# A change to a kernel

A Trainium2 kernel in Tile. Each change is traced through the code before it is run; then its result is given, and at the end why.

## The inputs

From the reference program:

~~~python
D_MODEL = 1024
BATCH = 1
SEQ = 128
DEPTH = 2
DEC_BATCH = 1
DEC_SEQ = 512
PAST_LEN = 128
GRID_W = 64
FNET_GROUPS = 4
FNET_GDIM = 64
FNET_WIDTH = FNET_GROUPS * FNET_GDIM
RET_HEADS = 6
RET_DK = 64
RET_DV = 64
HG_HEADS = 6
HG_DK = 64
HG_DV = 64
RET_WIDTH = RET_HEADS * RET_DV
HG_WIDTH = HG_HEADS * HG_DV
MIX_WIDTH = FNET_WIDTH + RET_WIDTH + HG_WIDTH
IN_SIZES = (FNET_WIDTH,
            RET_HEADS * RET_DK, RET_HEADS * RET_DK, RET_WIDTH, RET_WIDTH,
            HG_HEADS * HG_DK, HG_HEADS * HG_DK, HG_HEADS * HG_DK, HG_WIDTH, HG_WIDTH)
IN_WIDTH = sum(IN_SIZES)
D_FF = -(-(8 * D_MODEL) // (3 * 256)) * 256
CHUNK = 64
ROPE_BASE = 10000.0
LN_EPS = 1e-5
N_MOD = 6
ALPHA = (2 * DEPTH) ** 0.25
BETA = (8 * DEPTH) ** -0.25
kernel_name = "hybrid_fnet_retnet_hgrn2_diffusion_step"
_drawn_inputs = setup_inputs
def setup_inputs(seed: int = 0) -> dict:
    key = jax.random.key(seed)
    ks = jax.random.split(key, 17)
    f32 = jnp.float32
    def nrm(k, shape, s):
        return s * jax.random.normal(k, shape, f32)
    base_decay = np.log(-np.log(1.0 - 2.0 ** (-5.0 - np.arange(RET_HEADS))))
    return {
        "x_prompt": nrm(ks[0], (BATCH, SEQ, D_MODEL), 1.0),
        "x_sample": nrm(ks[1], (DEC_BATCH, DEC_SEQ, D_MODEL), 1.0),
        "c": nrm(ks[2], (DEC_BATCH, D_MODEL), 1.0),
        "state_ret": nrm(ks[3], (DEC_BATCH, DEPTH, 2, RET_HEADS, RET_DK, RET_DV), 0.5),
        "state_hgrn": nrm(ks[4], (DEC_BATCH, DEPTH, 2, HG_HEADS, HG_DK, HG_DV), 0.5),
        "c_ctx": nrm(ks[5], (D_MODEL,), 1.0),
        "w_mod": nrm(ks[6], (DEPTH, D_MODEL, N_MOD * D_MODEL), 0.5 * D_MODEL ** -0.5),
        "b_mod": nrm(ks[7], (DEPTH, N_MOD * D_MODEL), 0.02),
        "w_in": nrm(ks[8], (DEPTH, D_MODEL, IN_WIDTH), D_MODEL ** -0.5),
        "w_out": nrm(ks[9], (DEPTH, MIX_WIDTH, D_MODEL), BETA * MIX_WIDTH ** -0.5),
        "ret_log_decay": jnp.asarray(base_decay, f32) + nrm(ks[10], (DEPTH, 2, RET_HEADS), 0.05),
        "hg_lower_bound": nrm(ks[11], (2, DEPTH, HG_HEADS * HG_DK), 1.0),
        "ln_g": 1.0 + nrm(ks[12], (DEPTH, 2, D_MODEL), 0.02),
        "ln_b": nrm(ks[13], (DEPTH, 2, D_MODEL), 0.02),
        "w_gate": nrm(ks[14], (DEPTH, D_MODEL, D_FF), D_MODEL ** -0.5),
        "w_up": nrm(ks[15], (DEPTH, D_MODEL, D_FF), D_MODEL ** -0.5),
        "w_down": nrm(ks[16], (DEPTH, D_FF, D_MODEL), BETA * D_FF ** -0.5),
    }
def setup_inputs(seed=0):
    import zlib
    import numpy as np
    out = dict(_drawn_inputs(seed))
    spreads = {}
    factors = {'state_ret': 7.103, 'state_hgrn': 169.257}
    for name, (base, spread) in spreads.items():
        noise = np.random.default_rng([zlib.crc32(name.encode()), seed]).standard_normal(out[name].shape)
        drawn = base * np.exp(spread * noise) if base else spread * noise
        out[name] = __import__('jax').numpy.asarray(drawn.astype(out[name].dtype))
    for name, factor in factors.items():
        out[name] = (out[name] * factor).astype(out[name].dtype)
    return out
~~~

## The kernel

This version passes the check below. Parts that the changes do not touch are left out, as marked.

~~~python
from collections import deque
from contextlib import ExitStack
import concourse.bass as bass
import concourse.tile as tile
from concourse import mybir
from concourse._compat import with_exitstack
F32 = mybir.dt.float32
F32R = mybir.dt.float32r
BF16 = mybir.dt.bfloat16
U8 = mybir.dt.uint8
AF = mybir.ActivationFunctionType
ALU = mybir.AluOpType
L = 2
D = 1024
T = 640
NK = 8
NFF = 22
GROUPS = (((0, 4), (4, 4), (8, 4), (12, 4), (16, 6)), ((0, 4), (4, 4), (8, 4), (12, 4), (16, 6)))
ALPHA = float((2 * L) ** 0.25)
EPS = 1e-5
P = dict(pf=(0,), hf=0, hf4=2, vr0=1.0, vr=3.0, ew=5, lm=0, beg=12.0, dve=7.9, pace0=2.8, pace1=2.4, pace2=3.0, r=6.5, b=6.5, lev=2.4, v=6.1, hn=2.9, mixm=6.0, co=3.5, rco=4.0, rcs=3.0, norm=3.0)
HALVES = ((0, 256), (256, 384))
HH = (slice(0, 512), slice(512, 1024))
SWAP16 = [i ^ 16 for i in range(32)]
def pick(t2, p0, p1, off, dims):
    b = t2[p0:p1, 0:1]
    return bass.AP(b.tensor, b.offset + off, [list(list(b.ap)[0])] + [list(d) for d in dims])
class Slots:
    def __init__(self):
        self.rings, self.idle, self.held, self.size, self.n = {}, {}, {}, {}, 0
    def add(self, pool, kind, size, n, own=False):
        for i in range(n):
            self.rings[self.n] = (pool.ring(size, name=f"{kind}_{i}"), own)
            self.idle.setdefault(kind, deque()).append((self.n, self.n))
            self.n += 1
        self.size[kind] = size // 4
    def drop(self, *kinds):
        for kind in kinds:
            self.idle[kind] = deque(e for e in self.idle[kind] if not self.rings[e[1]][1])
    def lasting(self, kind):
        return [e for e in self.idle[kind] if not self.rings[e[1]][1]]
    def move(self, kind, to):
        e = self.lasting(kind)[0]
        self.idle[kind].remove(e)
        self.idle.setdefault(to, deque()).append(e)
        self.size[to] = self.size[kind]
    def view(self, kind, i, name, shape, dt):
        t = self.rings[i][0].tile([128, self.size[kind]], dt, name=name)
        n = 1
        for d in shape[1:]:
            n *= d
        v = t[:, 0:n]
        if len(shape) > 2:
            ax = "abcd"[:len(shape) - 1]
            v = v.rearrange(f"p ({' '.join(ax)}) -> p {' '.join(ax)}", **dict(zip(ax, shape[1:])))
        self.held[id(v)] = (kind, i, v)
        return v
    def get(self, kind, name, shape, dt=F32):
        assert self.idle[kind], f"no {kind} for {name}: {[n for n in self.names(kind)]}"
        return self.view(kind, self.idle[kind].popleft()[1], name, shape, dt)
    def names(self, kind):
        return [str(v.tensor.name) for k, i, v in self.held.values() if k == kind]
    def again(self, t, name, shape, dt=F32):
        kind, i, _ = self.held.pop(id(t))
        return self.view(kind, i, name, shape, dt)
    def rot(self, kind, name, shape, dt=F32):
        i = self.idle[kind].popleft()[1]
        self.idle[kind].append((self.n, i))
        v = self.view(kind, i, name, shape, dt)
        del self.held[id(v)]
        return v
    def free(self, *tiles):
        for t in tiles:
            kind, i, _ = self.held.pop(id(t))
            self.n += 1
            self.idle[kind].append((self.n, i))
    def oldest(self, kinds):
        return min((k for k in kinds if self.idle.get(k)), key=lambda k: self.idle[k][0])
    def can(self, **need):
        return all(sum(len(self.idle.get(c, ())) for c in (("wh", "vh") if k == "W" else (k,))) >= (n() if callable(n) else n)
                   for k, n in need.items())
class Order:
    def __init__(self):
        self.now = 0.0
        self.threads = []
    def pe(self, us):
        self.now += us
    def start(self, gen):
        self.threads.append([gen, 0.0, None])
# ... lines 90 to 103 left out
    def due(self, most=6):
        while most > 0 and self.step():
            most -= 1
    def finish(self):
        while self.threads:
            if not self.step():
                t = [th[1] for th in self.threads if th[1] > self.now]
                assert t, "threads wait for each other"
                self.now = min(t)
class Kernel:
    def __init__(self, ctx, tc, a, outs):
        self.tc, self.nc, self.a, self.outs = tc, tc.nc, a, outs
        nc = tc.nc
        PS = bass.MemoryType.PSUM
        self.const = ctx.enter_context(tc.tile_pool(name="const", bufs=1))
        self.wp = ctx.enter_context(tc.tile_pool(name="wp", bufs=1))
        self.actp = ctx.enter_context(tc.tile_pool(name="actp", bufs=1))
        self.psp = ctx.enter_context(tc.tile_pool(name="psp", bufs=8, space=PS))
        dram = ctx.enter_context(tc.tile_pool(name="dram", bufs=1, space=bass.MemoryType.DRAM))
# ... lines 123 to 129 left out
        self.xd = dram.tile([T, D], F32, name="xd")
        self.gd = dram.tile([L, 2, 2, D], F32, name="gd")
        c = self.const
        def load(name, shape, eng=nc.gpsimd):
            t = c.tile(list(shape), F32, name=name)
            eng.dma_start(t, a[name])
            return t
# ... lines 137 to 139 left out
        self.bonesr = c.tile([128, 128], F32R, name="bonesr")
# ... lines 141 to 146 left out
        self.mhalf = c.tile([128, 1], F32, name="mhalf")
        nc.vector.memset(self.mhalf, -0.5)
        self.epsc = c.tile([128, 1], F32, name="epsc")
        nc.vector.memset(self.epsc, EPS)
        self.jb = c.tile([128, 512], BF16, name="jb")
        self.modV = c.tile([128, L, 6, 2, NK], F32, name="modV")
        self.vT = c.tile([128, 32], F32, name="vT")
    def ps(self, name):
        return self.psp.tile([128, 512], F32, tag="ps", name=name, bufs=8)
    def ax(self, name, dt=F32R):
        return self.get("ax", name, (128, T), dt)
    def hts(self, name):
        return [self.actp.tile([128, NK, T], F32R, tag=f"hT{i}", name=f"{name}{i}", bufs=1) for i in range(2)]
    def split(self, raw, hi, lo, eng=None):
        self.nc.scalar.copy(hi, raw)
        (eng or self.nc.vector).tensor_tensor(lo, raw, hi.bitcast(F32), ALU.subtract)
    def loadw(self, src, kind=None, eng=None):
        kind = kind or self.mem.oldest(("wh", "vh"))[0]
        raw = self.mem.rot("wr", "wraw", (128, 1024))
        self.nc.sync.dma_start(raw, src)
        hi, lo = self.get(kind + "h", "whi", (128, 1024), F32R), self.get(kind + "l", "wlo", (128, 1024), F32R)
        self.split(raw, hi, lo, eng)
        return hi, lo
    def mm3(self, out, lh, ll, rh, rl, first, last):
        mm = self.nc.tensor.matmul
        mm(out, lh, rh, start=first, stop=False)
        mm(out, lh, rl, start=False, stop=False)
        mm(out, ll, rh, start=False, stop=last)
    def fm_half(self, w, hT, h, name):
        ps = self.ps(name)
        c0, n = HALVES[h]
        for k in range(NK):
            ks = slice(k * 128, (k + 1) * 128)
            self.mm3(ps[:, :n], w[0][:, ks], w[1][:, ks], hT[0][:, k, c0:c0 + n], hT[1][:, k, c0:c0 + n],
                     k == 0, k == NK - 1)
        return ps
    def silu_c(self, rp):
        nc = self.nc
        cvec = self.cvec
        cs = rp.tile([128, NK, 32], F32, name="cs")
        nc.vector.memset(cs, 0.0)
        csg = rp.tile([128, NK, 2], F32, name="csg")
        nc.scalar.activation(out=csg, in_=cvec, func=AF.Sigmoid)
        nc.vector.tensor_tensor(cs[:, :, 0:2], csg, cvec, ALU.mult)
        return cs
    def modulation0_k(self, ps, cs, wm, k):
        for j in range(4):
            c0 = 512 * (k % 2) + 128 * j
            self.nc.tensor.matmul(ps[32 * j:32 * j + 32, 0:128], cs[:, k, :], wm[:, c0:c0 + 128],
                                  start=(k == 0), stop=(k == NK - 1), tile_position=(0, 32 * j))
    def modulation0_rows(self, rp, ps):
        rows = rp.tile([128, 128], F32, tag="mrows", name="mrows", bufs=2)
        self.nc.vector.tensor_copy(rows, ps[:, 0:128])
        return rows
    def modulation0(self, rows, q):
        nc = self.nc
        pt = self.ps("modpt")
        nc.tensor.transpose(pt[:, 0:128], rows, self.ident)
        ks = slice(2 * q, 2 * q + 2)
        for w in range(2):
            src = pt[:, 0:128].rearrange("p (w b s) -> p w s b", w=2, b=2)[:, w, 0:2, :]
            nc.vector.tensor_tensor(self.modV[:, 0, w, :, ks], src,
                                    self.bmf[:, 0, w, ks].unsqueeze(1).to_broadcast([128, 2, 2]), ALU.add)
        v = self.modV[:, 0, 1, :, ks]
        nc.vector.tensor_scalar(v, v, 1.0, None, ALU.add)
    def modulation(self, l, which, pace, dve):
# ... lines 213 to 218 left out
        acc = self.const.tile([128, 6, 2, 2, NK], F32, name="acc", tag="acc", bufs=1)
        ahead, tails = deque(), deque()
        def load(h, n, k):
            wt = again(wts.popleft(), "wm", (128, 512))
            wts.append(wt)
            r0 = (which[n] * NK + k) * 128
            keep(nc.sync.dma_start(wt, self.a["w_modT"][l, r0:r0 + 128, h * 512:(h + 1) * 512]))
            ahead.append((h, n, k, wt))
        def finish_tails(left):
            while len(tails) > left:
                t, d = tails.popleft()
                keep(nc.scalar.activation(out=t, in_=t, func=AF.Copy, accum_out=d))
        for h in range(2):
            for s in range(2):
                csb[s] = again(csb[s], "csb", (128, 512))
                nc.sync.dma_start(csb[s], self.a["crow"][s, h * 512:(h + 1) * 512].unsqueeze(0).to_broadcast([128, 512]))
                if dve:
                    j = again(wts.popleft(), "junk", (128, 512))
# ... lines 237 to 259 left out
        for n, w in enumerate(which):
            v = self.modV[:, l, w] if w not in (2, 5) else acc[:, n, 0]
            nc.vector.tensor_tensor(v, acc[:, n, 0], acc[:, n, 1], ALU.add)
            nc.vector.tensor_tensor(v, v, self.bmf[:, l, w].unsqueeze(1).to_broadcast([128, 2, NK]), ALU.add)
            if w in (1, 4):
                nc.vector.tensor_scalar(v, v, 1.0, None, ALU.add)
# ... lines 266 to 272 left out
    def ln_rs(self, sp, st):
        nc = self.nc
        ag = sp.tile([128, 2], F32, tag="bnag", name="bnag", bufs=2)
        nc.vector.bn_aggr(ag, st)
        ve = sp.tile([128, 1], F32, tag="bnve", name="bnve", bufs=2)
        nc.gpsimd.tensor_scalar(ve, ag[:, 1:2], EPS, None, ALU.add)
        rs = sp.tile([128, 1], F32, tag="bnrs", name="bnrs", bufs=2)
        nc.gpsimd.tensor_tensor(rs, ve, self.mhalf, ALU.pow)
        return ag, rs
    def ln_scale(self, sp, st):
        ag, rs = self.ln_rs(sp, st)
        nm = sp.tile([128, 1], F32, tag="bnnm", name="bnnm", bufs=2)
        self.nc.vector.tensor_scalar(nm, ag[:, 0:1], rs, -1.0, ALU.mult, ALU.mult)
        return rs, nm
    def stats(self, sp):
        return sp.tile([128, 2, 6], F32, tag="bnst", name="bnst", bufs=4)
    def norm(self, sp, x, st):
        nc = self.nc
        rs, nm = self.ln_scale(sp, st)
        xn = sp.tile([128, D], F32, tag="y", name="xn", bufs=2)
        for h in range(2):
            nc.scalar.activation(out=xn[:, HH[h]], in_=x[:, HH[h]], func=AF.Identity, scale=rs, bias=nm)
        return xn
    def norm_T(self, sp, l, which, t, xn, hT, fast, parts=((0, 4), (4, 4))):
        nc = self.nc
        s = 1 if t == 4 else 0
        for k0, n in parts:
            pt = self.ps("lnT")
            for kk in range(n):
                k = k0 + kk
                nc.tensor.transpose(pt[:, kk * 128:(kk + 1) * 128], xn[:, k * 128:(k + 1) * 128], self.ident)
            hf = sp.tile([128, n, 128], F32, tag="hf", name="hf", bufs=2)
            for kk in range(n):
# ... lines 306 to 312 left out
            hs = hT[0][:, k0:k0 + n, t * 128:(t + 1) * 128]
            nc.scalar.copy(hs, hf)
            (nc.vector if fast else nc.gpsimd).tensor_tensor(hT[1][:, k0:k0 + n, t * 128:(t + 1) * 128], hf,
                                                             hs.bitcast(F32), ALU.subtract)
    def unit(self, fn, needs=(), us=2.6, mem=None):
        self.units.append((fn, tuple(needs), us, mem or {}))
    def have(self, *keys):
        return all(self.at.get(k, 1e18) <= self.o.now for k in keys)
    def mark(self, key, us=0.0):
        self.at[key] = self.o.now + us
    def run_units(self, ahead=6):
        o = self.o
        while self.units:
            o.due()
            for i, (fn, needs, us, mem) in enumerate(self.units[:ahead]):
                if self.have(*needs) and self.can(**mem):
                    del self.units[i]
                    fn()
                    o.pe(us)
                    break
            else:
# ... lines 334 to 336 left out
    def tm_weights(self, l, g):
        return [self.loadw(self.a["w_tm"][l, g, j]) for j in range(2)]
    def tm_part(self, ps, t, ws, hT, half):
        for k in range(4 * half, 4 * half + 4):
            wh, wl = ws[half]
            ks = slice((k % 4) * 256, (k % 4 + 1) * 256)
            ts = slice(t * 128, (t + 1) * 128)
            self.mm3(ps[:, 0:256], hT[0][:, k, ts], hT[1][:, k, ts], wh[:, ks], wl[:, ks], k == 0, k == NK - 1)
    def tm_unit(self, l, g, t, ws, hT):
        ps = self.ps("tps")
        for half in range(2):
            self.tm_part(ps, t, ws, hT, half)
        if g == 3:
            self.mark(("V", l, g, t), P["v"])
            self.nc.scalar.copy(self.Us[:, t, :] if t < 4 else self.Up, ps[:, 0:256])
        else:
            self.tm_out(l, g, t, ps, 2)
    def tm_out(self, l, g, t, ps, n):
        self.mark(("V", l, g, t), P["v"])
        for j in range(n):
            i = 2 * g + j
            dst = (self.VH[i] if i < 3 else self.VR[i - 3])[:, t, :]
            (self.nc.scalar.copy if j % 2 else self.nc.vector.tensor_copy)(dst, ps[:, j * 128:(j + 1) * 128])
    def tm_part0(self, ps, t, w, hT, q):
        ts = slice(t * 128, (t + 1) * 128)
        for k in (2 * q, 2 * q + 1):
            ks = slice((k % 2) * 512, (k % 2 + 1) * 512)
            self.mm3(ps, hT[0][:, k, ts], hT[1][:, k, ts], w[0][:, ks], w[1][:, ks], k == 0, k == NK - 1)
    def v_tiles(self, names):
        return [self.get("ax", n, (128, 5, 128)) for n in names]
    def tm_units(self, l, g, hT, needs=()):
        ws = {}
        def one(t):
            if g not in ws:
                ws[g] = self.tm_weights(l, g)
            self.tm_unit(l, g, t, ws[g], hT)
            if t == 4:
                for w in ws[g]:
                    self.free(*w)
        for t in range(5):
            self.unit(lambda t=t: one(t), [("hT", l, t)] + list(needs), 2.6, {"W": 2} if t == 0 else None)
    def mixers(self, l, hT, mp):
        nc, a, o = self.nc, self.a, self.o
        self.mp = mp
        wa = a["w_fm"][l]
        mem = self.mem
        mem.add(mp, "m4", 4096, 4, True)
        mem.add(mp, "m3", 3072, 6, True)
        mem.add(mp, "m2", 2048, 8, True)
        self.raws, self.mix = [None] * 6, [None] * NK
        mskf = self.m4("mskf", (128, 7, 128))
        nc.sync.dma_start(mskf, a["masks"])
        self.msk = mp.tile([128, 7, 128], U8, name="msk")
        nc.vector.tensor_copy(self.msk, mskf)
        self.free(mskf)
        self.forget_bounds(l)
        self.PF, self.PK = self.m3("PF", (128, 2, 3, 128)), self.m3("PK", (128, 2, 3, 128))
        self.Pq = self.m2("Pq", (128, 3, 128))
        self.Us, self.Up = self.m4("Us", (128, 4, 256)), self.m2("Up", (128, 256))
        self.hg = {}
        w = {}
        def half(i, h, name, us):
            if h == 0:
                w[i] = self.loadw(wa[i])
            ps = self.fm_half(w[i], hT, h, name)
            if h:
                self.free(*w[i])
            return ps
        hn = [[("hT", l, 0), ("hT", l, 1)], [("hT", l, 2), ("hT", l, 3), ("hT", l, 4)]]
        def b_unit(c, i, h):
            ps = half(3 * c + i, h, f"p{i}", 0)
            if i == 0 and h == 0:
                self.hg[c] = (self.m4("F", (128, 2, 512)), self.m4("K", (128, 2, 512)), self.m2("q"))
            F, K, q = self.hg[c]
            cols = slice(h * 256, (h + 1) * 256)
            if i < 2:
                parts = [(ps[:, 0:256], F[:, 1 - i, cols], K[:, i, cols])]
                if h:
                    parts.append((ps[:, 256:384], self.PF[:, 1 - i, c, :], self.PK[:, i, c, :]))
                for src, f, k in parts:
                    nc.scalar.activation(out=f, in_=src, func=AF.Sigmoid)
# ... lines 418 to 424 left out
            else:
                for src, d in [(ps[:, 0:256], q[:, cols])] + ([(ps[:, 256:384], self.Pq[:, c, :])] if h else []):
                    nc.scalar.activation(out=d, in_=src, func=AF.Sigmoid)
                    nc.vector.tensor_tensor(d, d, src, ALU.mult)
# ... lines 429 to 468 left out
        def add(fn, n, *args, needs=(), mem=({}, {})):
            def run(h):
                fn(*args, h)
                self.mark(("u", l, fn, *args, h))
            first = []
            if n > 1 and args != (0, 0):
                c, i = args
                first = [("u", l, fn, c, i - 1, 1) if i else ("u", l, fn, c - 1, n - 1, 1)]
            for h in range(2):
                self.unit(lambda h=h: run(h), hn[h] + list(needs) + (first if h == 0 else [("u", l, fn, *args, 0)]),
                          2.6 if h == 0 else 3.9, dict(mem[h], W=1) if h == 0 else mem[h])
# ... lines 480 to 492 left out
        def early_weights():
            for n, k in enumerate(self.korder):
                i = max(0, n - 2)
                yield lambda: ("u", l, e_unit, min(P["ew"] + i, 5), 0) in self.at and self.can(W=2 if n < 7 else 1)
                self.wo[k] = self.loadw(a["w_out"][l, k * 128:(k + 1) * 128, :])
        def more_room():
            yield lambda: self.have(("Hdone",), ("Rdone",), ("Fdone",))
            for _ in range(4):
                yield lambda: len(mem.lasting("m4")) >= 2
                mem.move("m4", "vh")
                mem.move("m4", "vl")
# ... lines 504 to 518 left out
    def m4(self, name, shape=(128, 1024), dt=F32):
        return self.get("m4", name, shape, dt)
    def m3(self, name, shape=(128, 768), dt=F32):
        return self.get("m3", name, shape, dt)
    def m2(self, name, shape=(128, 512), dt=F32):
        return self.get("m2", name, shape, dt)
    def forget_bounds(self, l):
        nc, mp, hlb = self.nc, self.mp, self.hlb
        if l == 0:
            return
        mxv = mp.tile([128, 2, 3], F32, name="mxv")
        nc.vector.tensor_tensor(mxv, hlb[:, :, 0, :], hlb[:, :, 1, :], ALU.max)
        ex = mp.tile([128, 2, 2, 3], F32, name="ex")
        for d in range(2):
            nc.vector.tensor_tensor(ex[:, :, d, :], hlb[:, :, d, :], mxv, ALU.subtract)
        nc.scalar.activation(out=ex, in_=ex, func=AF.Exp)
        sm = mp.tile([128, 2, 3], F32, name="sm")
        nc.vector.tensor_tensor(sm, ex[:, :, 0, :], ex[:, :, 1, :], ALU.add)
        nc.vector.reciprocal(sm, sm)
        for d in range(2):
            nc.vector.tensor_tensor(ex[:, :, d, :], ex[:, :, d, :], sm, ALU.mult)
        self.lb = mp.tile([128, 2, 3], F32, name="lbv")
        nc.vector.tensor_tensor(self.lb, ex[:, :, 0, :], ex[:, :, 1, :], ALU.add)
        nc.vector.tensor_tensor(self.lb, self.lb, ex[:, :, 0, :], ALU.subtract)
        self.om = mp.tile([128, 2, 3], F32, name="om")
        nc.vector.tensor_scalar(self.om, self.lb, -1.0, 1.0, ALU.mult, ALU.add)
    def decay_rates(self):
        nc, c = self.nc, self.const
        ea = c.tile([128, L, 2, 6], F32, name="ea")
        nc.scalar.activation(out=ea, in_=self.lda, func=AF.Exp)
        nc.vector.tensor_scalar(ea, ea, -1.0, None, ALU.mult)
        ec = c.tile([128, L, 3, 2], F32, name="ec")
        nc.scalar.activation(out=ec, in_=self.ldc, func=AF.Exp)
        nc.vector.tensor_scalar(ec, ec, -1.0, None, ALU.mult)
        gam = c.tile([128, L, 3, 2], F32, name="gam")
        nc.scalar.activation(out=gam, in_=ec, func=AF.Exp, scale=128.0)
        zt = c.tile([128, L, 2, 6], F32, name="zt")
# ... lines 556 to 559 left out
    def decays(self, l):
        nc, mp, a = self.nc, self.mp, self.a
        rt = self.m2("rt", (128, 4, 128))
        nc.sync.dma_start(rt, a["rtab"])
# ... lines 564 to 570 left out
        DT = self.DT = self.m3("DT", (128, 6, 128))
# ... lines 572 to 574 left out
        nc.scalar.activation(out=DT, in_=DT, func=AF.Exp)
        nc.vector.tensor_tensor(DT, DT, self.ident.unsqueeze(1).to_broadcast([128, 6, 128]), ALU.add)
        self.free(rt)
    def cross_states(self, l, kind, ct, KT, Tsc, V, S):
        nc, a = self.nc, self.a
        pu = self.ps("U")[:, 0:384].rearrange("p (d n v) -> p d n v", d=2, n=3)
        for n in range(3):
            for d in range(2):
                tt, cc = (4, n) if ct is None else ((n if d == 0 else n + 1), ct)
                for hh in range(2):
                    hs = slice(64 * hh, 64 * hh + 64)
                    nc.tensor.matmul(pu[hs, d, n, :], KT[:, d, n, hs], V[cc][:, tt, hs], start=True, stop=True)
        self.o.pe(1.35)
        self.free(KT)
        if ct is None:
            fs = self.m2("fs", (128, 2, 3, 64))
            nc.scalar.copy(fs, pu)
            for hh in range(2):
                for d in range(2):
# ... lines 594 to 602 left out
    def new_states(self, l, kind, ct):
        S = self.m4("S", (128, 2, 4, 64))
        for hh in range(2):
            hs = slice(64 * hh, 64 * hh + 64)
            self.nc.sync.dma_start(S[hs, :, 0, :], self.a["s0"][l, kind, ct, hs, :, hs])
        if kind == 0:
            self.center(S[:, :, 0, :], S[:, :, 0, :], 2, 1)
        return S
    def cross_out(self, kind, ct, AT, S, Qd, V):
        nc = self.nc
        base = 3 if kind == 0 else 0
        po = self.ps("o")
        nu = 3 if ct is None else 4
        for u in range(nu):
            tt, cc = (4, u) if ct is None else (u, ct)
            out = po[:, u * 128:(u + 1) * 128]
            if ct is not None:
                for d in range(2):
                    for hh in range(2):
                        hs = slice(64 * hh, 64 * hh + 64)
                        nc.tensor.matmul(out[hs], S[hs, d, u if d == 0 else 3 - u, :], Qd[d][hs, u * 128:(u + 1) * 128],
                                         start=(d == 0), stop=False)
            for hh in range(2):
                v = V[cc][:, tt] if ct is not None or kind else self.prompt_v(cc)[:, 0]
                nc.tensor.matmul(out[64 * hh:64 * hh + 64], v[:, 64 * hh:64 * hh + 64], AT[:, hh, u, :],
                                 start=(ct is None), stop=True)
        self.o.pe(3.2 if ct is not None else 1.0)
        self.free(AT)
        if ct is None:
            for c in range(3):
                nc.scalar.copy(self.raws[base + c][:, 512:640], po[:, c * 128:(c + 1) * 128])
            self.free(*V)
        else:
            self.free(S)
            self.owed -= kind == 0
            self.raws[base + ct] = self.get("ax", "raw", (128, T))
            nc.scalar.copy(self.raws[base + ct][:, 0:512], po)
    def center(self, out, x, n, heads=2):
        nc = self.nc
        m = self.mp.tile([128, 8], F32, tag="cmean", name="cmean", bufs=1)[:, 0:n]
        xv, ov = (v.rearrange("p a (h v) -> p a h v", h=heads) for v in (x, out))
        m4 = m.rearrange("p (a h) -> p a h", h=heads)
        nc.vector.tensor_reduce(m4, xv, axis=mybir.AxisListType.X, op=ALU.add)
        nc.vector.scalar_tensor_tensor(ov, m4.unsqueeze(3).to_broadcast([128, n // heads, heads, 64]), -1.0 / 64, xv,
                                       ALU.mult, ALU.add)
    def hgrn(self, l, ct):
# ... lines 649 to 653 left out
        if ct is None:
            bases = (self.PF, self.PK, self.Pq)
            F, K = (t.rearrange("p d c w -> p d (c w)") for t in (self.PF, self.PK))
            q = self.Pq.rearrange("p c w -> p (c w)")
        else:
            bases = self.hg.pop(ct)
            F, K, q = bases
        nu = 3 if ct is None else 4
        W = nu * 128
        Qx = self.m4("Qx", (128, 2, W))
        ks = self.m2("ks", (128, W))
        nc.gpsimd.tensor_tensor(ks, K[:, 0, :], K[:, 1, :], ALU.add)
        nc.vector.tensor_tensor(Qx, F, q.unsqueeze(1).to_broadcast([128, 2, W]), ALU.mult)
        AT = self.m4("AT", (128, 2, nu, 128))
        Qf, Kf = Qx.rearrange("p d w -> p (d w)"), K.rearrange("p d w -> p (d w)")
        Tt, toff = F.rearrange("p d w -> p (d w)"), 0
        Tn, tnext = self.m4("Tm", (128, 2 * W)), 0
        Cs = deque(self.m2("C") for _ in range(2))
        def composite(lev):
            s = 1 << lev
            C = self.mem.again(Cs.popleft(), "C", (128, W))
            Cs.append(C)
            nc.scalar.copy(pick(C, 0, 128, 0, [[2 * s, W // s // 2], [s, 2], [1, s]]),
                           pick(Kf, 0, 128, 0, [[2 * s, W // s // 2], [W + s, 2], [1, s]]))
            return C
        C = composite(0)
        yield 2.0
        pd = [self.ps("pd") for _ in range(2)]
        for u in range(nu):
            for hh in range(2):
                pr, us = slice(64 * hh, 64 * hh + 64), slice(u * 128, (u + 1) * 128)
                nc.tensor.matmul(pd[hh][:, us], ks[pr, us], q[pr, us], start=True, stop=True)
        self.o.pe(0.44 * nu)
        self.free(ks, bases[2])
        for hh in range(2):
            nc.scalar.copy(AT[:, hh], pd[hh][:, 0:W].rearrange("p (u i) -> p u i", u=nu))
        yield 1.0
        S = None
        for lev in range(7):
            s = 1 << lev
            nb = W // s
            np_ = nb // 2
            pl = [self.ps("pl") for _ in range(2)]
            for u in range(nu):
                for hh in range(2):
                    p0 = 64 * hh
                    nc.tensor.matmul(pl[hh][:, u * 128:(u + 1) * 128], C[p0:p0 + 64, u * 128:(u + 1) * 128],
                                     pick(Qf, p0, p0 + 64, u * 128, [[2 * s, 64 // s], [W + s, 2], [1, s]]),
                                     start=True, stop=True)
            self.o.pe(0.44 * nu)
            for d in range(2):
                kv = pick(Kf, 0, 128, d * (W + s), [[2 * s, np_], [1, s]])
                tv = pick(Tt, 0, 128, toff + (nb + 1 if d == 0 else 0), [[2, np_], [0, s]])
                self.kv.tensor_tensor(kv, kv, tv, ALU.mult)
            if lev < 6:
                C = composite(lev + 1)
            self.kv.tensor_tensor(pick(Tn, 0, 128, tnext, [[np_, 2], [1, np_]]),
                                  pick(Tt, 0, 128, toff, [[nb, 2], [2, np_]]),
                                  pick(Tt, 0, 128, toff + 1, [[nb, 2], [2, np_]]), ALU.mult)
            qv = pick(Qf, 0, 128, 0, [[W + s, 2], [2 * s, np_], [1, s]])
            nc.vector.tensor_tensor(qv, qv, pick(Tt, 0, 128, toff + 1, [[nb - 1, 2], [2, np_], [0, s]]), ALU.mult)
            for hh in range(2):
                pv = pl[hh][:, 0:W].rearrange("p (u i) -> p u i", u=nu)
                if lev < 5:
                    nc.vector.copy_predicated(AT[:, hh], self.msk[:, lev, :].unsqueeze(1).to_broadcast([128, nu, 128]), pv)
                else:
                    for b in range(128 // s):
                        rows, cols = (slice(s * i, s * i + s) for i in (b, b ^ 1))
                        nc.scalar.copy(AT[rows, hh, :, cols], pv[rows, :, cols])
            Tt, toff, tnext = Tn, tnext, tnext + 2 * np_
            if lev == 0:
                self.free(bases[0])
            if lev == 5:
                self.free(*Cs)
            if lev == 4 and ct is not None:
                yield lambda: self.can(m4=1)
                S = self.new_states(l, 1, ct)
            if lev == 1:
                self.mark(("Hfree", ct))
            yield P["lev"]
        self.mark(("Hlast", ct))
        yield lambda: self.can(m3=1)
        pk = [self.ps("pk") for _ in range(2)]
        KT = self.m3("KT", (128, 2, 3, 128))
        for d in range(2):
            for n in range(3):
                u = n if ct is None or d == 0 else n + 1
                nc.tensor.transpose(pk[d][:, n * 128:(n + 1) * 128], K[:, d, u * 128:(u + 1) * 128], self.ident)
            nc.scalar.copy(KT[:, d], pk[d][:, 0:384].rearrange("p (n c) -> p n c", n=3))
        self.o.pe(0.7)
        self.free(bases[1])
        yield 1.6
        Tsc = lambda d, c: Tn[:, toff + (1 - d) * nu + c:toff + (1 - d) * nu + c + 1]
        yield lambda: self.have(*(("V", l, g, t) for g in (0, 1) for t in range(5)))
        self.cross_states(l, 1, ct, KT, Tsc, self.VH, S)
        self.free(Tn)
        yield P["co"]
        yield lambda: ct is None or self.can(ax=1)
        self.cross_out(1, ct, AT, S, (Qx[:, 1, :], Qx[:, 0, :]), self.VH)
        self.free(Qx)
        if ct is None:
            self.mark(("Hdone",), 0.0)
    def prompt_v(self, c):
        t, i = self.RP[c // 2], 3 + c % 2
        return t[:, i:i + 1, :]
    def retention(self, l, ct):
# ... lines 760 to 767 left out
        else:
            q, k = bases = (self.rqk.pop((ct, 0)), self.rqk.pop((ct, 1)))
        nu = 3 if ct is None else 4
        pl = [self.ps("pr") for _ in range(2)]
        for u in range(nu):
            for hh in range(2):
                pr, us = slice(64 * hh, 64 * hh + 64), slice(u * 128, (u + 1) * 128)
                nc.tensor.matmul(pl[hh][:, us], k[pr, us], q[pr, us], start=True, stop=True)
        pk = self.ps("pk")
        for u in range(nu):
            nc.tensor.transpose(pk[:, u * 128:(u + 1) * 128], k[:, u * 128:(u + 1) * 128], self.ident)
        self.o.pe(0.55 * nu)
        KT = self.m3("KT", (128, 2, 3, 128))
        pkv = pk.rearrange("p (u h k) -> p u h k", u=4, h=2)
        for d in range(2):
            kt = KT[:, d].rearrange("p u (h k) -> p u h k", h=2)
            if ct is None:
                z = self.zt[:, d, :].rearrange("p (c h) -> p c h", h=2).unsqueeze(3).to_broadcast([128, 3, 2, 64])
                nc.vector.tensor_tensor(kt, pkv[:, 0:3], z, ALU.mult)
            else:
# ... lines 788 to 791 left out
        AT = self.m4("AT", (128, 2, nu, 128))
        for hh in range(2):
            if ct is None:
                dv = self.DT.rearrange("p (c h) i -> p h c i", h=2)[:, hh]
            else:
                dv = self.DT[:, 2 * ct + hh, :].unsqueeze(1).to_broadcast([128, nu, 128])
            nc.vector.tensor_tensor(AT[:, hh], pl[hh][:, 0:nu * 128].rearrange("p (u i) -> p u i", u=nu), dv, ALU.mult)
        Qd = S = None
        if ct is not None:
            Qx = self.m4("Qr", (128, 2, 512))
            for d in range(2):
                nc.gpsimd.tensor_tensor(Qx[:, d, :].rearrange("p (u i) -> p u i", u=4),
                                        q.rearrange("p (u i) -> p u i", u=4),
                                        self.G[:, ct, d, :].unsqueeze(1).to_broadcast([128, 4, 128]), ALU.mult)
            Qd = (Qx[:, 0, :], Qx[:, 1, :])
            S = self.new_states(l, 0, ct)
            V = self.VR[ct]
# ... lines 809 to 815 left out
        yield lambda: ct is None or self.can(ax=1)
        self.cross_out(0, ct, AT, S, Qd, self.VR)
        self.mark(("Rlast", l, ct))
        if ct is None:
# ... lines 820 to 824 left out
    def head_norms(self, l, kind):
# ... lines 826 to 829 left out
        HV = ((0, 320), (320, 320))
# ... lines 831 to 840 left out
        for i in range(3):
            sq = sqs[i]
            for c0, n in HV:
                pv = self.ps("var")
                ins = [(self.bonesr, p[:, c0:c0 + n]) for p in parts[i]] if kind else [(self.bones, sq[:, c0:c0 + n])]
                for w, x in ins:
                    nc.tensor.matmul(pv[:, :n], w, x, start=x is ins[0][1], stop=x is ins[-1][1])
                nc.scalar.activation(out=sq[:, c0:c0 + n], in_=pv[:, :n], func=AF.Ln, bias=self.epsc)
            if kind:
                self.free(*parts[i])
# ... lines 851 to 858 left out
    def fourier(self, l):
        nc, a, mp = self.nc, self.a, self.mp
        yield lambda: self.have(*(("V", l, 3, t) for t in range(5))) and self.can(m4=3, m3=3, ax=2)
        U = self.Us
# ... lines 863 to 873 left out
        of = [self.ax(f"of{c}", F32) for c in range(2)]
        for par in range(2):
# ... lines 876 to 883 left out
            for c in range(2):
                ch = slice(c * 128, (c + 1) * 128)
                pf = self.ps("fp")
                for tt in range(2):
# ... lines 888 to 896 left out
                for cs in range(2):
                    cc = slice(cs * 256, (cs + 1) * 256)
                    self.mm3(po[:, 0:256], c64r[:, 0, cs, :], c64r[:, 1, cs, :], ph[:, cc], plo[:, cc], cs == 0, cs == 1)
                self.o.pe(0.7)
                nc.scalar.copy(of[c][:, 0:512].rearrange("p (k r) -> p r k", r=2)[:, par, :], po[:, 0:256])
                yield 0.5
            self.free(ph, plo)
        self.free(ue, c64r)
        for c in range(2):
            ch = slice(c * 128, (c + 1) * 128)
            pp = self.ps("fpp")
            nc.tensor.matmul(pp[:, 0:256], self.Up[:, ch], dp, start=True, stop=True)
            p2 = self.m2("p2", (128, 256))
            nc.scalar.copy(p2, pp[:, 0:256])
            yield 1.0
            po = self.ps("fo")
            for cs in range(2):
                nc.tensor.matmul(po[:, 0:128], c64[:, cs, :], p2[:, cs * 128:(cs + 1) * 128], start=(cs == 0), stop=(cs == 1))
            self.o.pe(0.9)
            nc.scalar.copy(of[c][:, 512:640], po[:, 0:128])
# ... lines 917 to 925 left out
    def feed(self, l, fp):
        nc, a, o = self.nc, self.a, self.o
        korder, wo = self.korder, self.wo
        xr = fp.tile([128, 5, D], F32, name="xr")
        for t in range(5):
            nc.sync.dma_start(xr[:, t, :], (a["x"] if l == 0 else self.xd)[t * 128:(t + 1) * 128, :])
        def pin(ins, late):
            if late:
                self.tc.keep_in_program_order(ins)
        def gates(g):
            r = []
            for s in range(2):
                gt = fp.tile([128, D], F32, tag="gate", name="gate", bufs=2)
                pin(nc.sync.dma_start(gt, self.gd[l, g, s, :].unsqueeze(0).to_broadcast([128, D])), g)
                r.append(gt)
            return r
        def lnpar(i):
            r = []
            for nm in ("ln_g", "ln_b"):
                v = fp.tile([128, D], F32, tag=nm, name=nm)
                pin(nc.sync.dma_start(v, a[nm][l, i, :].unsqueeze(0).to_broadcast([128, D])), i)
                r.append(v)
            return r
        def residual(t, h, ps, g, first, st=None):
            x, gt = xr[:, t, HH[h]], g[1 if t == 4 else 0]
            nc.vector.tensor_tensor(ps, ps, gt[:, HH[h]], ALU.mult)
            if first:
                nc.vector.scalar_tensor_tensor(x, x, ALPHA, ps, ALU.mult, ALU.add)
            else:
                nc.vector.tensor_tensor(x, x, ps, ALU.add)
            if st is not None:
                nc.vector.bn_stats(st[:, h, :], x)
        def post(t, x, st, par, key, which, hT, dst):
# ... lines 959 to 961 left out
            y = fp.tile([128, D], F32, tag="y", name="y", bufs=2)
            mu = fp.tile([128, 1], F32, tag="bnmu", name="bnmu", bufs=2)
# ... lines 964 to 980 left out
            def later():
                yield begin + P["beg"] - o.now
                for part in ((0, 4), (4, 4)):
                    with self.tc.high_priority(offset=2000):
                        self.norm_T(fp, key[1], which, t, xn, hT, fast, (part,))
                    o.pe(0.45)
                    if not fast and part[0] == 0:
                        yield 0.1
                self.mark(key, P["norm"])
# ... lines 990 to 1019 left out
        def later_modulation():
            yield lambda: ("gu", l, P["lm"]) in self.at
            if l == 0:
                yield from self.modulation(0, (5,), P["pace1"], False)
                yield from self.modulation(1, range(6), P["pace2"], False)
# ... lines 1025 to 1029 left out
        def gu_unit(f, h):
            if f not in wgu:
                wgu[f] = (self.loadw(a["w_gate"][l, f]), self.loadw(a["w_up"][l, f], eng=nc.gpsimd if f in P["pf"] else None))
                sgs[f] = fp.tile([128, T], F32, tag="sg", name="sg", bufs=1)
# ... lines 1034 to 1069 left out
        def last(t, x, st):
            if l < L - 1:
                post(t, x, st, par1, ("hT", l + 1, t), 0, hT, self.xd[t * 128:(t + 1) * 128, :])
            else:
                post(t, x, st, par1, None, 0, None,
                     self.outs["ys"][t * 128:(t + 1) * 128, :] if t < 4 else self.outs["yp"])
        def gu(f, h):
            self.unit(lambda: gu_unit(f, h), hn[h] + ([("gu", l, f)] if h else []), 5.2 if h == 0 else 7.8,
                      {"W": 2} if h == 0 else {"ax": 2})
# ... lines 1079 to 1096 left out
            def tm2(g, t):
                if g not in ws:
                    ws[g] = self.tm_weights(l + 1, g)
                    self.mark(("tm2", g))
                self.tm_unit(l + 1, g, t, ws[g], hT)
                left[g] -= 1
                if not left[g]:
                    for w in ws[g]:
                        self.free(*w)
# ... lines 1106 to 1116 left out
def trunk(ctx: ExitStack, tc: tile.TileContext, a, outs):
    ctx.enter_context(tc.manual_schedule(engines={mybir.EngineType.PE}))
    K = Kernel(ctx, tc, a, outs)
    nc = tc.nc
    K.o, K.units, K.at, K.dve, K.kv = Order(), [], {}, 0.0, nc.gpsimd
    hT = K.hts("hT")
    with tc.tile_pool(name="ini", bufs=1) as ip:
# ... lines 1124 to 1130 left out
        def load_x(*ts):
            for t in ts:
                xt = ip.tile([128, D], F32, tag="x0", name="x0", bufs=5)
                nc.sync.dma_start(xt, a["x"][t * 128:(t + 1) * 128, :])
                xts.append(xt)
        load_x(*range(5))
        for q in range(4):
            for kp in range(4):
# ... lines 1139 to 1141 left out
                else:
                    w = ip.tile([128, 1024], F32, tag="wm", name="wm", bufs=4)
# ... lines 1144 to 1153 left out
        pss, mps = [None] * 5, [None] * 4
        def weights(q, *ks):
            if mps[q] is None:
                mps[q] = K.ps("modps")
            for k in ks:
                K.modulation0_k(mps[q], cs, wms[4 * q + k // 2], k)
        def norm(t, q):
            K.norm_T(ip, 0, 0, t, xts[t], hT, t % 2 == 0, ((2 * q, 2),))
        def part(t, q):
            if q == 0:
                pss[t] = K.ps("tps")
            K.tm_part0(pss[t], t, ws[q], hT, q)
            if q == 3:
                K.tm_out(0, 0, t, pss[t], 4)
                K.mark(("V", 0, 1, t), P["v"])
# ... lines 1169 to 1172 left out
        def between():
            K.o.pe(2.1)
            K.o.due()
# ... lines 1176 to 1199 left out
    for l in range(L):
        K.VR += K.v_tiles(("VR1", "VR2"))
        with tc.tile_pool(name=f"M{l}", bufs=1) as mp:
            K.mixers(l, hT, mp)
        with tc.tile_pool(name=f"F{l}", bufs=1) as fp:
            hT = K.feed(l, fp)
def _tables():
    import numpy as np
    f = np.float32
    def r12(v):
        v = np.ascontiguousarray(v, f)
        b = v.view(np.uint32)
        b = (b + np.uint32(0x7FF) + ((b >> np.uint32(12)) & np.uint32(1))) & np.uint32(0xFFFFF000)
        return b.view(f)
# ... lines 1214 to 1218 left out
    t["rtab"] = np.stack([np.maximum(rel, 0), np.maximum(-rel, 0), np.tile(i + 1, (128, 1)), np.tile(128 - i, (128, 1))],
# ... lines 1220 to 1222 left out
    for lev in range(7):
# ... lines 1224 to 1233 left out
    def two_parts(v):
        v = v.astype(f)
        h = r12(v)
        return np.stack([h, v - h])
# ... lines 1238 to 1255 left out
    def n(v):
        return np.asarray(v)
# ... lines 1258 to 1267 left out
    tiles = []
# ... lines 1269 to 1289 left out
        for hh in range(2):
# ... lines 1291 to 1293 left out
_OUTS = {"yp": (128, D), "ys": (512, D), "sr": (L, 2, 6, 64, 64), "sh": (L, 2, 6, 64, 64)}
def kernel(**inputs):
# ... lines 1296 to 1300 left out
    for k, v in _arrange(**inputs).items():
        arrays[f"in_{k}"] = v
        args[k] = nc.dram_tensor(f"in_{k}", v.shape, mybir.dt.from_np(v.dtype), kind="ExternalInput").ap()
    for k, s in _OUTS.items():
        outs[k] = nc.dram_tensor(f"out_{k}", s, F32, kind="ExternalOutput").ap()
# ... lines 1306 to 1311 left out
~~~

## The check

Each version is built for the chip and then run in the instruction-level simulator with its race detector on. The run must end, and the outputs must be finite and agree with the reference within bounds. A version can fail by a data race, a semaphore race, a deadlock, NaN or inf, wrong values, a read of memory that it has not written, or a refusal by the build. The simulator fills memory that was never written with NaN and refuses most reads of bytes that still belong to an earlier tile. Tile gives a tile its slot at its first write; tiles of one tag take their slots in the order in which the code first writes them, while other ready work may be reordered; a deadlock over slots is found when the kernel is built. The race detector takes semaphore waits and drains, with what follows from them, as order. Queue order serves between TensorE's matmuls and transposes, except in the row-tile case below; on another engine it does not order a compute instruction's write after an earlier compute instruction's read, whatever the distance. It also counts as data races, when nothing orders them, two engines on one PSUM bank and 32-partition quadrant, reads included; two matmuls from different row tiles of one tiling mode into one bank and quadrant; and two Pool instructions in which different Q7 cores both read or both write the same 16 partitions, the cores being counted from each operand's start partition. A wait on an engine's compute instruction covers its earlier compute instructions. Most reads of SBUF or PSUM bytes last written under another tensor's name are refused, padding included.

## Change 1, to the kernel above

~~~diff
--- before.py
+++ after.py
@@ -386,8 +386,9 @@
         self.raws, self.mix = [None] * 6, [None] * NK
         mskf = self.m4("mskf", (128, 7, 128))
         nc.sync.dma_start(mskf, a["masks"])
-        self.msk = mp.tile([128, 7, 128], U8, name="msk")
-        nc.vector.tensor_copy(self.msk, mskf)
+        self.msk = mp.tile([128, 5, 64], U8, name="msk")
+        for b in (slice(0, 64), slice(64, 128)):
+            nc.vector.tensor_copy(self.msk[b], mskf[b, 0:5, b])
         self.free(mskf)
         self.forget_bounds(l)
         self.PF, self.PK = self.m3("PF", (128, 2, 3, 128)), self.m3("PK", (128, 2, 3, 128))
@@ -678,28 +679,34 @@
             return C
         C = composite(0)
         yield 2.0
-        pd = [self.ps("pd") for _ in range(2)]
-        for u in range(nu):
-            for hh in range(2):
-                pr, us = slice(64 * hh, 64 * hh + 64), slice(u * 128, (u + 1) * 128)
-                nc.tensor.matmul(pd[hh][:, us], ks[pr, us], q[pr, us], start=True, stop=True)
+        A = AT.rearrange("p h u i -> p (h u) i")
+        def halves(ps):
+            return ps[:, 0:W].rearrange("p (g i) -> p g i", i=64)
+        def blocks():
+            for u in range(nu):
+                for hh in range(2):
+                    for b in range(2):
+                        t0 = u * 128 + 64 * b
+                        yield slice(64 * hh, 64 * hh + 64), slice(64 * b, 64 * b + 64), hh * nu + u, b, t0
+        pd = self.ps("pd")
+        for pr, rows, g, b, t0 in blocks():
+            nc.tensor.matmul(halves(pd)[rows, g], ks[pr, t0:t0 + 64], q[pr, t0:t0 + 64], start=True, stop=True)
         self.o.pe(0.44 * nu)
         self.free(ks, bases[2])
-        for hh in range(2):
-            nc.scalar.copy(AT[:, hh], pd[hh][:, 0:W].rearrange("p (u i) -> p u i", u=nu))
+        nc.scalar.copy(A[:, :, 0:64], halves(pd))
         yield 1.0
         S = None
         for lev in range(7):
             s = 1 << lev
             nb = W // s
             np_ = nb // 2
-            pl = [self.ps("pl") for _ in range(2)]
-            for u in range(nu):
-                for hh in range(2):
-                    p0 = 64 * hh
-                    nc.tensor.matmul(pl[hh][:, u * 128:(u + 1) * 128], C[p0:p0 + 64, u * 128:(u + 1) * 128],
-                                     pick(Qf, p0, p0 + 64, u * 128, [[2 * s, 64 // s], [W + s, 2], [1, s]]),
-                                     start=True, stop=True)
+            pl = self.ps("pl")
+            for pr, rows, g, b, t0 in blocks():
+                if lev < 6:
+                    qs = pick(Qf, pr.start, pr.stop, t0, [[2 * s, 32 // s], [W + s, 2], [1, s]])
+                else:
+                    qs = Qf[pr, (1 - b) * W + t0 + 64 - 128 * b:(1 - b) * W + t0 + 128 - 128 * b]
+                nc.tensor.matmul(halves(pl)[rows, g], C[pr, t0:t0 + 64], qs, start=True, stop=True)
             self.o.pe(0.44 * nu)
             for d in range(2):
                 kv = pick(Kf, 0, 128, d * (W + s), [[2 * s, np_], [1, s]])
@@ -712,14 +719,18 @@
                                   pick(Tt, 0, 128, toff + 1, [[nb, 2], [2, np_]]), ALU.mult)
             qv = pick(Qf, 0, 128, 0, [[W + s, 2], [2 * s, np_], [1, s]])
             nc.vector.tensor_tensor(qv, qv, pick(Tt, 0, 128, toff + 1, [[nb - 1, 2], [2, np_], [0, s]]), ALU.mult)
-            for hh in range(2):
-                pv = pl[hh][:, 0:W].rearrange("p (u i) -> p u i", u=nu)
-                if lev < 5:
-                    nc.vector.copy_predicated(AT[:, hh], self.msk[:, lev, :].unsqueeze(1).to_broadcast([128, nu, 128]), pv)
-                else:
-                    for b in range(128 // s):
-                        rows, cols = (slice(s * i, s * i + s) for i in (b, b ^ 1))
-                        nc.scalar.copy(AT[rows, hh, :, cols], pv[rows, :, cols])
+            pv = halves(pl)
+            if lev < 5:
+                nc.vector.copy_predicated(A[:, :, 0:64], self.msk[:, lev, :].unsqueeze(1).to_broadcast([128, 2 * nu, 64]), pv)
+            elif lev == 5:
+                for b in range(4):
+                    rows, cols = slice(32 * b, 32 * b + 32), slice(32 - 32 * (b % 2), 64 - 32 * (b % 2))
+                    nc.scalar.copy(A[rows, :, cols], pv[rows, :, cols])
+            else:
+                nc.scalar.copy(A[64:128, :, 64:128], A[64:128, :, 0:64])
+                for b in range(2):
+                    rows, cols = slice(64 * b, 64 * b + 64), slice(64 - 64 * b, 128 - 64 * b)
+                    nc.scalar.copy(A[rows, :, cols], pv[rows])
             Tt, toff, tnext = Tn, tnext, tnext + 2 * np_
             if lev == 0:
                 self.free(bases[0])
~~~

### Trace

1. The hunks in order.
- `mixers`: `self.msk` shrinks from (128, 7, 128) to (128, 5, 64) U8. Two VectorE copies, one per partition half, fill it from `mskf[b, 0:5, b]`.
- `hgrn`, before the levels: new view `A` of `AT`, helpers `halves` and `blocks`. `pd` goes from two PSUM tiles to one, with 64x64 matmul outputs, and one ScalarE copy goes to `A[:, :, 0:64]`.
- `hgrn`, level matmuls: `pl` goes from two PSUM tiles to one. Moving operand `qs` has two forms, split at level 6.
- `hgrn`, evacuation: a predicated copy over 64 columns for levels 0-4, four copies at level 5, and a shift plus two copies at level 6.

2. Mask bytes. Is every byte of `msk` written before use? The first trip has b = 0:64, writing `msk[0:64]`, shape (64, 5, 64), from rows and columns 0:64. The second has b = 64:128, from rows and columns 64:128. Source and destination shapes agree and all 128 partitions are filled. `mskf` is loaded by DMA first. The read is `self.msk[:, lev, :]` with lev at most 4, inside five levels. How `masks` is filled is left out, but the diagonal half-blocks are taken from the same table as before. This closes.

3. Shapes of the views. For ct given, nu = 4 and W = 512: `halves` gives (128, 8, 64), and `A` from (128, 2, 4, 128) gives (128, 8, 128). Index g = hh*nu+u runs from 0 to 7 and matches the (h u) merge. For the prompt, nu = 3, W = 384, six groups. One tile is [128, 512] F32, 2048 bytes, one bank. The sizes close.

4. Values at the levels below 6. `blocks` yields t0 = u*128 + 64*b. At lev 0, s = 1: pick `[[2, 32], [W+1, 2], [1, 1]]` from t0 gives 64 columns; even positions come from direction 0, odd ones from direction 1. At lev 3, s = 8: `[[16, 4], [W+8, 2], [1, 8]]`, 64 columns. At lev 5, s = 32: `[[64, 1], [W+32, 2], [1, 32]]`, 64 columns. Since 64 is a multiple of 2s throughout, these equal the old columns restricted to the diagonal half-blocks. Cross-half entries were needed only at level 6, where s = 64. This closes.

5. Level 6 operand. The old pattern took columns 0:64 from direction 0 at u*128 and columns 64:128 from direction 1 at W + u*128 + 64. New b = 0: start W + t0 + 64 = W + u*128 + 64, length 64. New b = 1: t0 = u*128 + 64, start t0 - 64 = u*128, length 64. Rows 0:64 pair with columns 64:128 and the reverse, as `rows, cols` in the evacuation expects. This closes.

6. Is `AT` fully written before `cross_out` reads it? The `pd` copy writes columns 0:64 on all partitions. At level 6, `A[64:128, :, 64:128]` receives the lower diagonal block, and the b = 0 copy writes rows 0:64, columns 64:128. The b = 1 copy then overwrites rows 64:128, columns 0:64. The shift is issued first, and its read against this later write is a tracked dependency on one tile; Tile supplies the waits for that. At level 5, b = 0 writes columns 32:64 and b = 1 columns 0:32, the opposite 32-blocks; b = 2 and 3 repeat this in local coordinates. All four quarters of `AT` are covered. This closes.

7. Accumulation bits. Every matmul here carries `start=True, stop=True`, and none continues a sum. Several of them clear the bits of one bank, but only bits are cleared, and no later matmul of the set adds. This closes.

8. PSUM writers by row tile. For nu = 4 the `pd` loop issues:
- u=0, hh=0, b=0: operands at partitions 0:64, output partitions 0:64, g = 0, columns 0:64.
- u=0, hh=0, b=1: operands 0:64, output 64:128, g = 0.
- u=0, hh=1, b=0: operands `ks[64:128, 0:64]`, output partitions 0:64, g = 4, columns 256:320.
- u=0, hh=1, b=1: operands 64:128, output 64:128, g = 4.
A middle trip, u=2, hh=1, b=0, writes g = 6 on partitions 0:64; the last, u=3, hh=1, b=1, writes g = 7 on 64:128.
Do two row tiles share a bank and quadrant? The first and third do: the contraction partitions put one on row tile 0 and the other on row tile 64, both K = 64 and M = 64, hence one tiling mode. Both write quadrants 0 and 1 of the single bank `pd`. Their columns differ, but the Trainium skill's PSUM page states that the hazard is by bank and quadrant, and that row tiles of one mode colliding there raise the error or give wrong sums.

9. Does anything order them? In the removed code, `pd[hh]` and `pl[hh]` gave each row half a bank of its own. Now nothing stands between the matmuls of `blocks()`: no other engine's instruction, only PE issue order. `manual_schedule` keeps PE in program order, which is queue order. The check accepts queue order between TensorE instructions except across row tiles, and the Trainium skill's tensor page says that tiles on different row groups run concurrently. Tile's dependency tracking likewise gives two TensorE instructions queue order only. The pair stays unordered.

10. The other places. `halves(pl)` repeats the pattern at all seven levels. `cross_out` keeps row half hh on output partitions 64*hh, so its row tiles meet different quadrants; `retention` still uses two banks. The new copies read the bank only after the PE waits that Tile emits. ScalarE reading and writing partitions 64:128 at level 6 keeps one start partition, a legal form.

11. Weighing. The arithmetic of the split holds and the operands are legal as far as printed. The fault met first is in the `pd` loop, on the first `hgrn` call: matmuls from row tiles 0 and 64 into one bank and quadrant with no wait between. It follows from the operand partitions on every schedule, so a data race is the forecast.

Verdict before the run: it fails with a data race (chance of passing: 4 in 100).

### Result

The version failed with a data race.

~~~text
PsumBankConflict: PSUM bank conflict (core 0): PE WRITE(pd_1151) and the earlier PE WRITE(pd_1151) both use PSUM bank 7, partitions 0-31, and nothing orders them: the earlier instruction is PE instruction #509 and engine PE is only synchronized with PE instructions through #412. PSUM collision: two Tensor Engine matmuls from different row tiles (stationary operands at SBUF partitions 0 and 64, tiling mode 64x64) write the same PSUM bank quadrant (partitions 0-63 and 0-63) without ordering. The PE array runs different row tiles of one tiling mode concurrently; on trn2 this is NRT error 1004 (PSUM_COLLISION) at 4 or more fp32 columns per matmul and silently wrong sums at 1-2 columns.
Prior Instruction I-1152 :  PE Matmult wait:S[DVE_49]>=119 out=[dt.float32@pd_1151_set:[[512, 64], [1, 64]]] in=[dt.float32@q_855_set:[[512, 64], [1, 64]], dt.float32@ks_1112_set:[[512, 64], [1, 64]]] start_tensor_calc=True stop_tensor_calc=True tile_size=(64, 64) tile_position=(0, 0) 
Current Instruction I-1154 :  PE Matmult out=[dt.float32@pd_1151_set+256:[[512, 64], [1, 64]]] in=[dt.float32@q_855_set+32768:[[512, 64], [1, 64]], dt.float32@ks_1112_set+32768:[[512, 64], [1, 64]]] start_tensor_calc=True stop_tensor_calc=True tile_size=(64, 64) tile_position=(64, 0) 
~~~

## Trying a fix

Steps 8 and 9 found it: instructions #509 (I-1152, tile_position (0, 0)) and I-1154 (tile_position (64, 0)) are the hh = 0 and hh = 1 matmuls into `pd_1151`, bank 7. The same slip stands in `pl`. A repair must give each hh its own bank, keeping 64-column blocks.

~~~diff
--- before.py
+++ after.py
@@ -680,7 +680,7 @@
         C = composite(0)
         yield 2.0
-        A = AT.rearrange("p h u i -> p (h u) i")
+        A = [AT[:, hh] for hh in range(2)]
         def halves(ps):
-            return ps[:, 0:W].rearrange("p (g i) -> p g i", i=64)
+            return [t[:, 0:64 * nu].rearrange("p (u i) -> p u i", i=64) for t in ps]
         def blocks():
             for u in range(nu):
@@ -688,11 +688,12 @@
                     for b in range(2):
                         t0 = u * 128 + 64 * b
-                        yield slice(64 * hh, 64 * hh + 64), slice(64 * b, 64 * b + 64), hh * nu + u, b, t0
-        pd = self.ps("pd")
-        for pr, rows, g, b, t0 in blocks():
-            nc.tensor.matmul(halves(pd)[rows, g], ks[pr, t0:t0 + 64], q[pr, t0:t0 + 64], start=True, stop=True)
+                        yield slice(64 * hh, 64 * hh + 64), slice(64 * b, 64 * b + 64), hh, u, b, t0
+        pd = [self.ps("pd") for _ in range(2)]
+        for pr, rows, hh, u, b, t0 in blocks():
+            nc.tensor.matmul(halves(pd)[hh][rows, u], ks[pr, t0:t0 + 64], q[pr, t0:t0 + 64], start=True, stop=True)
         self.o.pe(0.44 * nu)
         self.free(ks, bases[2])
-        nc.scalar.copy(A[:, :, 0:64], halves(pd))
+        for Ah, pv in zip(A, halves(pd)):
+            nc.scalar.copy(Ah[:, :, 0:64], pv)
         yield 1.0
         S = None
@@ -701,11 +702,11 @@
             nb = W // s
             np_ = nb // 2
-            pl = self.ps("pl")
-            for pr, rows, g, b, t0 in blocks():
+            pl = [self.ps("pl") for _ in range(2)]
+            for pr, rows, hh, u, b, t0 in blocks():
                 if lev < 6:
                     qs = pick(Qf, pr.start, pr.stop, t0, [[2 * s, 32 // s], [W + s, 2], [1, s]])
                 else:
                     qs = Qf[pr, (1 - b) * W + t0 + 64 - 128 * b:(1 - b) * W + t0 + 128 - 128 * b]
-                nc.tensor.matmul(halves(pl)[rows, g], C[pr, t0:t0 + 64], qs, start=True, stop=True)
+                nc.tensor.matmul(halves(pl)[hh][rows, u], C[pr, t0:t0 + 64], qs, start=True, stop=True)
             self.o.pe(0.44 * nu)
             for d in range(2):
@@ -720,16 +721,16 @@
             qv = pick(Qf, 0, 128, 0, [[W + s, 2], [2 * s, np_], [1, s]])
             nc.vector.tensor_tensor(qv, qv, pick(Tt, 0, 128, toff + 1, [[nb - 1, 2], [2, np_], [0, s]]), ALU.mult)
-            pv = halves(pl)
-            if lev < 5:
-                nc.vector.copy_predicated(A[:, :, 0:64], self.msk[:, lev, :].unsqueeze(1).to_broadcast([128, 2 * nu, 64]), pv)
-            elif lev == 5:
-                for b in range(4):
-                    rows, cols = slice(32 * b, 32 * b + 32), slice(32 - 32 * (b % 2), 64 - 32 * (b % 2))
-                    nc.scalar.copy(A[rows, :, cols], pv[rows, :, cols])
-            else:
-                nc.scalar.copy(A[64:128, :, 64:128], A[64:128, :, 0:64])
-                for b in range(2):
-                    rows, cols = slice(64 * b, 64 * b + 64), slice(64 - 64 * b, 128 - 64 * b)
-                    nc.scalar.copy(A[rows, :, cols], pv[rows])
+            for Ah, pv in zip(A, halves(pl)):
+                if lev < 5:
+                    nc.vector.copy_predicated(Ah[:, :, 0:64], self.msk[:, lev, :].unsqueeze(1).to_broadcast([128, nu, 64]), pv)
+                elif lev == 5:
+                    for b in range(4):
+                        rows, cols = slice(32 * b, 32 * b + 32), slice(32 - 32 * (b % 2), 64 - 32 * (b % 2))
+                        nc.scalar.copy(Ah[rows, :, cols], pv[rows, :, cols])
+                else:
+                    nc.scalar.copy(Ah[64:128, :, 64:128], Ah[64:128, :, 0:64])
+                    for b in range(2):
+                        rows, cols = slice(64 * b, 64 * b + 64), slice(64 - 64 * b, 128 - 64 * b)
+                        nc.scalar.copy(Ah[rows, :, cols], pv[rows])
             Tt, toff, tnext = Tn, tnext, tnext + 2 * np_
             if lev == 0:
~~~

Each bank of `pd` and `pl` now receives matmuls from one row tile only; b = 0 and b = 1 differ in column tile and quadrants. Two banks per step is the count of the passing kernel, so the eight slots should suffice. Each bank holds nu * 64 columns, at most 256, and every column read is written. The remaining risk is a fault hidden behind the first, such as the level 6 shift followed by an overwrite on ScalarE, which Tile should order. Chance of passing: 89 in 100.

The patched version passed the check.

The run confirms, in the simulator, that one bank per `hh` in both `pd` and `pl` removes the conflict, and that the values agree with the reduced `msk` and the 64-column operands. The patched version was not run on a chip. The patch cures the fault and puts no wait between the matmuls of the two row tiles. The "must" before the patch was too strict: separate banks are one repair, and an order between the matmuls of the two row tiles would also meet the rule. It gives up the packing into one bank per step and the single copy over both row halves. The level 6 shift passed, though no run tested it alone.

## Why change 1 failed

The deciding rule comes from the Trainium skill's PSUM page and is repeated by the message: matmuls from different row tiles of one tiling mode must not write one bank and quadrant unordered, and PE queue order does not serve there. Before the change, `pd[hh]` and `pl[hh]` gave each row half a tile, and so a bank, of its own. A chip would be harmed: with 64 fp32 columns per matmul the page gives error 1004 (not run on a chip).

The trace in hindsight. Steps 8 and 9 decided it and hold. Step 2 rested on the left-out contents of `masks`. The patched version keeps the reduced `msk`, the 64-column operands and the evacuation with the level 6 shift, now once per `hh`, so its pass bears these parts out together in the simulator, though it tested none of them alone. The failing run stopped at `pd`, so it did not reach the same pattern in `pl`.

To carry over. When matmul outputs are packed into fewer PSUM tiles, list for each pair the operand start partition (row tile) against the bank and output quadrant; different row tiles of one mode need different banks or different quadrants, or an order between their matmuls that is more than queue order, whatever their columns.
